# A change to a kernel

A Trainium2 kernel in raw Bass. Each change is traced through the code before it is run; then its result is given, and at the end why.

## The inputs

From the reference program:

~~~python
D_MODEL = 1024
BATCH = 1
SEQ = 256
DEPTH = 2
D_MIX = D_MODEL
SSD_INNER = D_MODEL // 2
SSD_HEAD_DIM = 64
SSD_HEADS = SSD_INNER // SSD_HEAD_DIM
SSD_GROUPS = 2
SSD_HEADS_PER_GROUP = SSD_HEADS // SSD_GROUPS
SSD_STATE = 64
SSD_CONV = 4
SSD_CHUNK = 128
SSD_CONV_DIM = SSD_INNER + 2 * SSD_GROUPS * SSD_STATE
DT_MIN = 0.001
DT_MAX = 0.1
MLA_HEADS = 4
MLA_Q_RANK = D_MODEL // 4
MLA_KV_RANK = D_MODEL // 8
MLA_NOPE = 64
MLA_ROPE = 32
MLA_V = 64
MLA_OUT = MLA_HEADS * MLA_V
MLA_SCALE = (MLA_NOPE + MLA_ROPE) ** -0.5
MLA_Q_BLOCK = 128
ROPE_THETA = 10000.0
GM_GROUPS = 4
GM_GROUP_DIM = 64
GM_WIDTH = GM_GROUPS * GM_GROUP_DIM
GM_CHUNK = 128
IN_SIZES = (SSD_INNER, SSD_INNER, SSD_GROUPS * SSD_STATE, SSD_GROUPS * SSD_STATE, SSD_HEADS,
            MLA_Q_RANK, MLA_KV_RANK, MLA_ROPE, GM_WIDTH, GM_WIDTH)
D_IN = sum(IN_SIZES)
D_FF = 2816
N_EXPERTS = 8
TOP_K = 2
DN_ALPHA = (2 * DEPTH) ** 0.25
DN_BETA = (8 * DEPTH) ** -0.25
LN_EPS = 1e-5
RMS_EPS = 1e-6
def setup_inputs(seed=0):
    out = dict(first_inputs(seed))
    for name, value in second_inputs(seed + 1).items():
        if name != "x":
            out[name + "_2"] = value
    return out
def setup_inputs(seed=0):
    import zlib
    import numpy as np
    out = dict(_drawn_inputs(seed))
    spreads = {}
    factors = {'ssd_conv_b': 3.813,
     'ssd_d': 4.956,
     'ssd_norm_w': 4.964,
     'mla_q_norm': 8.0,
     'mla_kv_norm': 8.0,
     'gm_ln_g': 8.0,
     'gm_ln_b': 8.0,
     'b_mod_2': 3.017,
     'norm_mix_2': 8.0,
     'moba_q_norm_2': 8.0,
     'moba_k_norm_2': 8.0,
     'moba_out_norm_2': 8.0,
     'diff_q_norm_2': 8.0,
     'diff_k_norm_2': 8.0,
     'diff_lambda_2': 4.617,
     'diff_subln_2': 8.0,
     'norm_ffn_2': 7.094}
    for name, (base, spread) in spreads.items():
        noise = np.random.default_rng([zlib.crc32(name.encode()), seed]).standard_normal(out[name].shape)
        drawn = base * np.exp(spread * noise) if base else spread * noise
        out[name] = __import__('jax').numpy.asarray(drawn.astype(out[name].dtype))
    for name, factor in factors.items():
        out[name] = (out[name] * factor).astype(out[name].dtype)
    return out
~~~

## The kernel

This version passes the check below. Parts that the changes do not touch are left out, as marked.

~~~python
from contextlib import ExitStack, nullcontext
import concourse.bass as bass
from concourse import mybir
F32 = mybir.dt.float32
I32 = mybir.dt.int32
F32R = mybir.dt.float32r
ALU = mybir.AluOpType
ACT = mybir.ActivationFunctionType
AXX = mybir.AxisListType.X
ALPHA = (2 * 2) ** 0.25
LAM_INIT = [0.2, 0.35550906759096926]
MLA_SCALE = 96 ** -0.5
NEG = -1e30
NS = 6
NH = 3
NG = 3
SLOT = 2048
C_ID, C_TRI, C_MASK, C_SM, C_IOTA, C_ROPE, C_INV, C_ONE = 0, 128, 256, 640, 768, 896, 960, 968
C_ALL = 1096
# ... lines 20 to 27 left out
    def last(self):
        return self.sem, self.n
class Counting:
    def wait_ge(self, sem, value):
        return self
    def then_inc(self, sem, by):
        return self
# ... lines 35 to 49 left out
        self.i, self.held = 0, [None] * len(self.tiles)
# ... lines 51 to 53 left out
        before, self.held[b] = self.held[b], key
        self.of_key[key] = self.tiles[b]
        return self.tiles[b], before
    def of(self, *key):
        return self.of_key.get(key, self.tiles[0])
def hybrid_kernel(nc, a, out):
    ctx = ExitStack()
    with ctx:
# ... lines 62 to 72 left out
        ring, ring_lo = zip(*[sb_over(f"ring{i}", [128, SLOT], f"ring_lo{i}") for i in range(NS)])
        ring_hi = [sb(f"ring_hi{i}", [128, SLOT], F32R) for i in range(NH)]
        X = sb("X", [128, 2, 1024])
# ... lines 76 to 78 left out
        YT, yl = sb_over("YT", [128, 8, 256], "yl")
        PT = sb("PT", [128, 4304])
        YK = sb("YK", [128, 2, 1024])
# ... lines 82 to 88 left out
        cst = sb("cst", [128, C_ALL])
        pA = sb("pA", [128, 82])
        pB = sb("pB", [128, 36])
# ... lines 92 to 94 left out
        csil = sb("csil", [128, 16])
        small = sb("small", [128, 2, 24])
# ... lines 97 to 100 left out
        dlam = PT[:, 0:512].rearrange("p (l c) -> p l c", l=2)
# ... lines 102 to 112 left out
        pos = sb("pos", [128, 2], I32)
# ... lines 114 to 120 left out
        sstat = sb("sstat", [128, 96])
        lam = sb("lam", [128, 4])
        bank = [ctx.enter_context(nc.psum_tensor(f"bank{i}", [128, 512], F32)) for i in range(8)]
        Y = [bank[0:2], bank[2:4]]
        R = Banks(bank[4:8])
        R2 = Banks(bank[1:4])
# ... lines 127 to 133 left out
        inv2 = cst[:, C_INV:C_INV + 8]
        ones = cst[:, C_ONE:C_ONE + 128]
        zc = PT[:, 0:1024].rearrange("p (t c) -> p t c", t=2)
        P1 = PT[:, 1024:2896].rearrange("p (t c) -> p t c", t=2)
        QKf = QK[:, :, :, :].rearrange("p a b c -> p (a b c)")
        qTm = QKf[0:96, 0:1024].rearrange("p (h c) -> p h c", h=4)
        kTm = QKf[0:96, 1024:2048].rearrange("p (h c) -> p h c", h=4)
# ... lines 141 to 146 left out
        xc = YTf[:, 0:6 * 259].rearrange("p (k c) -> p k c", k=6)
        xv = XNf[:, 0:1536].rearrange("p (k c) -> p k c", k=6)
        rows1 = QKf[:, 0:2048].rearrange("p (t c) -> p t c", t=2)
        xtok = YK[:, :, 0:512]
        xdt = YTf[:, 0:1024].rearrange("p (t c) -> p t c", t=2)
# ... lines 152 to 154 left out
        lat = P1[:, :, 8:392]
# ... lines 156 to 177 left out
        def stat(n, *name):
            if name not in columns:
                if column[0] + n > 256:
                    column[0] = 0
                columns[name] = st[:, column[0]:column[0] + n]
                column[0] += n
            return columns[name]
        def bc(v, shape):
            return v.to_broadcast(shape)
        def acc_of(j):
            return acc[:, 1024 * j:1024 * j + 1024]
        ED = [[v.rearrange("p (h l) -> p h l", h=8) for v in pair] for pair in ((gate[1][:, :], gate[2][:, :]), (acc_of(0), acc_of(1)))]
        plan, where = [], {}
        def block(key, *parts):
            where[key] = len(plan)
            plan.append((key, parts))
# ... lines 194 to 201 left out
        def mods(*which):
            return [(("mod", m, j, p), (kview(2, 1024), krows(mod_src(m)[256 * p:256 * p + 256, 1024 * j:1024 * j + 1024])))
                    for m, j in which for p in range(4)]
# ... lines 205 to 207 left out
        def rowblocks(key, w):
            return [((*key, i), (kview(2, 1024), krows(w[256 * i:256 * i + 256, :]))) for i in ((2, 3, 0, 1) if key[0] == "wout" else range(4))]
# ... lines 210 to 233 left out
        def weave(main, extra, lead=2, tail=1):
            res, e = [], 0
            for i, b in enumerate(main):
                res.append(b)
                upto = min(len(extra), max(0, -(-(i + 1 - lead) * len(extra) // (len(main) - lead - tail))))
                res += extra[e:upto]
                e = upto
            return res
        def put_blocks(blocks):
            for b in blocks:
# ... lines 244 to 251 stand in the diff
        put_blocks(weave(moe_blocks(), mods((4, 2)), 6, 6))
        IN_MOE = [(4, 2)]
        for l in range(2):
            win2 = [(("win2", l, i), (kview(8, 256), krows(a["w_in_2"][l][:, 256 * i:256 * i + 256]))) for i in range(12)]
# ... lines 256 to 262 stand in the diff
        STAGE = [("win", 0, 1280), ("ffn", 0, "w1", 0), ("win", 1, 1280), ("moe", 0, "w13", 0, 0),
                 ("win2", 0, 0), ("ffn2", 0, "w1", 0), ("win2", 1, 0), ("ffn2", 1, "w1", 0)]
        END = [("wout", 0, 1), ("ffn", 0, "w2", 10), ("wout", 1, 1), ("moe", 0, "w13", 0, 0),
               ("wout2", 0, 3), ("ffn2", 0, "w2", 10), ("wout2", 1, 3), ("ffn2", 1, "w2", 10)]
# ... lines 267 to 274 stand in the diff
                if j == 2:
# ... lines 276 to 289 left out
        main, many, few = Signals("main"), Signals("many"), Signals("few")
        s_acc, s_pool, s_drain = signal("acc"), signal("pool"), [signal("drain_" + e) for e in ("pe", "act", "dve")]
        s_ring = [signal(f"ring{i}", 16) for i in range(NS)]
        s_c2, s_cst, s_x, s_pa, s_pb, s_pd, s_sm, s_ang = (signal(n, 16) for n in ("c2", "cst", "x", "pa", "pb", "pd", "sm", "ang"))
# ... lines 294 to 296 left out
        signals = [*main.all(), *many.all(), *few.all(), s_acc, s_pool, *s_drain, *s_ring, s_c2, s_cst, s_x, s_pa, s_pb, s_pd,
                   s_sm, s_ang, *s_rows.values(), s_ws, s_mla, s_out, *s_bias]
        counting = [True]
        def at(*name):
            if counting[0]:
                return main.act.sem, 0
            return when[name]
        def home(s, i):
# ... lines 305 to 310 stand in the diff
            for k in range(i + 2, i + look + 1):
                if k >= len(split) or (split[k][0:2] != split[i][0:2] and split[k][0] in ("win", "ffn", "win2", "ffn2")):
                    return min(k - 1, len(split) - 1)
            return min(i + look, len(split) - 1, moe0 + EARLY - 1 if i < moe0 else len(split))
        def tensor_program(pe):
# ... lines 316 to 321 left out
            def psum2(*key):
                ps, before = R2.take(key)
                if before is not None:
                    pe.wait_ge(*at("free", *before))
                return ps
# ... lines 327 to 334 left out
            def gemv(key):
                _, m, j, p = key
                w, ps = ring[where[key] % NS][:, :].rearrange("p (k c) -> p k c", k=2), Y[0][j]
                R.of_key["sum", m, j] = ps
                pe.wait_ge(*at("c silu"))
                pe.wait_ge(*at("arrived", where[key]))
                for k in range(2):
                    col = 2 * p + k + (0 if m < 4 else 8)
# ... lines 343 to 348 stand in the diff
                for i in range(8):
                    x = pe.matmul(ps[:, i:i + 1], v[:, 128 * i:128 * i + 128], ones[:, 0:1], start=False, stop=i == 7)
# ... lines 351 to 356 stand in the diff
                        pe.wait_ge(*at("acc", m, j))
                        for i in range(8):
                            x = pe.matmul(ps[:, i:i + 1], v[:, 128 * i:128 * i + 128], ones[:, 0:1], start=True, stop=True)
                        x.then_inc(*main.small(("sum", m, j)))
# ... lines 361 to 377 left out
            def out_block(name, l, i, y_free, first):
                summed(turn_of[name, l, i])
                pe.wait_ge(*at("y", name, l, i))
                if first:
                    for z in y_free:
                        pe.wait_ge(*at(*z))
                for t in range(2):
                    x = out_products(name, l, i, t, first, False)
                x.then_inc(*main.prod(("use", "main", (name, l, i))))
# ... lines 387 to 491 left out
            def mixer1(l, m):
# ... lines 493 to 540 left out
                def heads_turned():
                    for src, nm, ready in ((Qtok, "qT", "roped q"), (Ktok, "kT", "k tokens")):
                        for hp in range(2):
                            ps = psum(*M, nm, hp)
                            if hp == 0:
                                pe.wait_ge(*at(*M, ready))
                                if nm == "kT":
                                    pe.wait_ge(*at(*M, "kv tokens"))
                            for i in range(4):
                                h, t = 2 * hp + i // 2, i % 2
                                x = pe.transpose(ps[0:96, 128 * i:128 * i + 128], src[:, t, h, :], ident)
                            x.then_inc(*main.turn((*M, nm, "turned", hp)))
# ... lines 553 to 606 left out
                def spatial_weights():
# ... lines 608 to 611 left out
                    x.then_inc(*main.turn((*M, "ws turned")))
                def spatial():
                    ps = psum(*M, "gm")
                    pe.wait_ge(*at(*M, "wsT"))
                    pe.wait_ge(*at(*M, "gv", 1))
                    for c in range(2):
# ... lines 618 to 630 stand in the diff
                token_block(1792, 256)
                mla = attention((*M, "mla"), mla_heads(l))
                next(mla)
# ... lines 634 to 648 left out
                across_chunks()
                next(mla)
# ... lines 651 to 659 stand in the diff
                M = ("m2", l)
# ... lines 661 to 742 left out
            def moe_all():
                y_free = [("r", 2, t, h) for t in range(2) for h in range(2)]
                for e in range(8):
                    swiglu(many, ("moe", e), 3, y_free)
                    y_free = [("many", e, "kept", t, h) for t in range(2) for h in range(2)]
# ... lines 748 to 823 left out
            pe.wait_ge(*at("cst"))
            pe.wait_ge(*at("c rows"))
# ... lines 826 to 835 stand in the diff
            first_sum(1)
            pe.wait_ge(*at("pA rows"))
            x = pe.transpose(Y[1][1][:, 0:82], prmA[0:82, :], ident[0:82, 0:82])
            x.then_inc(*main.turn(("pA turned",)))
            pe.wait_ge(*at("pB rows"))
            pe.wait_ge(*at("pD"))
            x = pe.transpose(Y[1][0][:, 0:36], prmB[0:36, :], ident[0:36, 0:36])
            x.then_inc(*main.turn(("pB turned",)))
# ... lines 844 to 905 left out
        def scalar_program(act):
            done = [0]
            def high_halves(s, upto):
                while done[0] <= upto:
# ... lines 910 to 919 left out
                    act.activation(ring_hi[i % NH][:, 0:z], ring[n % NS][:, 0:z], ACT.Copy).then_inc(*s.hi(("hi", home(s, i), i)))
                    done[0] += 1
            def sd(name, ss):
                act.wait_ge(*at(*name, "var"))
                act.activation(ss, ss, ACT.Sqrt).then_inc(*main.act((*name, "sd")))
            def summed(place):
                for m, j in sums.get(place, []):
                    if j == 2:
                        for h in range(2):
# ... lines 929 to 935 stand in the diff
                act.activation(warm[:, :], ones[:, 0:1], ACT.Sqrt)
# ... lines 937 to 964 left out
            def mixed(M, steps, scale):
                for kk in steps:
                    if kk < 2:
                        act.wait_ge(*at(*M, "yT", "turned", kk))
                        ps = R.of(*M, "yT", kk)
                        for i in range(2):
                            x = act.activation(YT[:, 2 * kk + i, :], ps[:, 256 * i:256 * i + 256], ACT.Copy, scale=scale(2 * kk + i))
                            x.then_inc(*main.act())
                        main.act.when[("free", *M, "yT", kk)] = main.act.last()
                        act.wait_ge(*main.act.last())
                    else:
                        act.wait_ge(*at(*M, "yT", 2 * kk + 1))
                    act.activation(hh[:, 2 * kk:2 * kk + 2, :], YT[:, 2 * kk:2 * kk + 2, :], ACT.Copy).then_inc(*main.act((*M, "yh", kk)))
# ... lines 978 to 1028 left out
            def mixer1(l, m):
                M = ("m1", l)
                pc = 41 * l
                def token_block(c0, n):
# ... lines 1033 to 1036 left out
                    if c0 < 512:
                        act.activation(zc[:, :, c0:c0 + n], pv, ACT.Copy).then_inc(*main.act((*M, "z", c0), ("free", *M, "token", c0)))
                    else:
                        act.activation(P1[:, :, c0 - 1280:c0 - 1280 + n], pv, ACT.Copy).then_inc(*main.act((*M, "p1", c0), ("free", *M, "token", c0)))
                def feature_block(c0):
                    high_halves(main, ahead(turn_of["win", l, c0]))
                    summed(turn_of["win", l, c0])
                    ch = (c0 - 512) // 128
                    act.wait_ge(*at(*M, "feature", c0))
# ... lines 1046 to 1055 stand in the diff
                    for j, (k0, nk) in enumerate(((0, 2), (2, 1))):
                        act.wait_ge(*at(*M, "lat turned", j))
                        if j == 0 and l == 0:
                            act.wait_ge(*at("pA"))
# ... lines 1060 to 1065 left out
                def latents_projected():
                    for t in range(2):
                        act.wait_ge(*at(*M, "q", t))
                        ps = R.of(*M, "q", t)
                        act.activation(Qtok[:, t, :, :], ps[:, 0:384].rearrange("p (h c) -> p h c", h=4), ACT.Copy).then_inc(
                            *main.act((*M, "q tokens", t), ("free", *M, "q", t)))
                        act.wait_ge(*at(*M, "kv", t))
# ... lines 1073 to 1078 stand in the diff
                    act.wait_ge(*main.act.last())
                    act.activation(dt_, u_, ACT.Ln, bias=ones[:, 0:1]).then_inc(*main.act((*M, "ln")))
                    act.activation(sstat[:, 80:88], small[:, l, 8:16], ACT.Exp).then_inc(*main.act((*M, "rate")))
                def gates():
                    act.wait_ge(*main.act.last())
                    act.activation(G2[:, :, :], P1[:, :, 424:936], ACT.Gelu).then_inc(*main.act((*M, "gelu")))
# ... lines 1085 to 1108 left out
                def scale(kc):
                    return pA[:, pc + 30 + kc:pc + 31 + kc]
                def out_block(i):
                    high_halves(main, ahead(turn_of["wout", l, i]))
                    summed(turn_of["wout", l, i])
# ... lines 1114 to 1119 left out
                feature_block(768)
                latents_projected()
# ... lines 1122 to 1127 stand in the diff
                differences(1)
                next(mla)
# ... lines 1130 to 1137 left out
                next(mla)
                token_block(256, 256)
                next(mla)
# ... lines 1141 to 1149 stand in the diff
                out_block(1)
            def mixer2(l, m):
                M = ("m2", l)
                def project(i, dst, *waits):
# ... lines 1154 to 1160 left out
                def squares(gi):
                    act.wait_ge(*main.act.last())
                    if gi >= 2:
                        act.wait_ge(*at(*M, "roped", gi - 2))
                    s3 = qsq[:, 1024 * (gi % 2):1024 * (gi % 2) + 1024].rearrange("p (t c) -> p t c", t=2)
                    act.activation(s3, GB[:, gi % 2, :, :], ACT.Square).then_inc(*main.act((*M, "squares", gi)))
# ... lines 1167 to 1215 left out
                def scale(kc):
# ... lines 1217 to 1376 left out
        def vector_program(dve):
# ... lines 1378 to 1380 left out
            def settled():
                dve.wait_ge(*vec.last())
            def gemv(key):
                _, m, j, p = key
                w, v = ring[where[key] % NS][:, :].rearrange("p (k c) -> p k c", k=2), acc_of(j)
                if key == begins[m, j]:
                    dve.wait_ge(*at("bias", m, j))
                    if m == 0 and j == 0:
                        dve.wait_ge(*at("c silu"))
                dve.wait_ge(*at("arrived", where[key]))
                for k in range(2):
                    col = 2 * p + k + (0 if m < 4 else 8)
                    if key != begins[m, j] or k:
                        dve.wait_ge(*s_acc.last())
                    x = dve.scalar_tensor_tensor(v, w[:, k, :], csil[:, col:col + 1], v, ALU.mult, ALU.add)
                    x.then_inc(*s_acc(("mod used", m, j, p), ("acc", m, j)))
# ... lines 1397 to 1490 left out
            def mixed(M, steps, name, l, evac):
                for kk in steps:
                    if kk >= 2:
                        dve.wait_ge(*at(*M, "yT", "turned", kk))
                        ps = R.of(*M, "yT", kk)
                        for i in range(2):
                            x = evac(YT[:, 2 * kk + i, :], ps[:, 256 * i:256 * i + 256])
                            x.then_inc(*vec((*M, "yT", 2 * kk + i), ("free", *M, "yT", kk)))
                    z = slice(2 * kk, 2 * kk + 2)
                    dve.wait_ge(*at(*M, "yh", kk))
                    dve.tensor_tensor(yl[:, z, :], YT[:, z, :], hh[:, z, :].bitcast(F32), ALU.subtract).then_inc(*vec(("y", name, l, kk)))
# ... lines 1502 to 1515 left out
            def boundary(m, y_of, ready):
                def rows(t, h):
# ... lines 1518 to 1583 left out
                            dve.tensor_scalar(r[1], r[1], heads[i]["lam"], None, ALU.mult).then_inc(*vec())
# ... lines 1585 to 1598 left out
            def mixer1(l, m):
                M = ("m1", l)
                pc = 41 * l
# ... lines 1602 to 1604 left out
                def block(name, i):
                    low_halves(main, ahead(turn_of[name, l, i]))
                    summed(turn_of[name, l, i])
# ... lines 1608 to 1630 stand in the diff
                    for t in range(2):
                        dve.tensor_scalar(lat[:, t, 0:256], P1[:, t, 8:264], ssq[:, t:t + 1], None, ALU.mult)
                        x = dve.tensor_scalar(lat[:, t, 256:384], P1[:, t, 264:392], sskv[:, t:t + 1], None, ALU.mult)
                    x.then_inc(*vec((*M, "lat")))
                def roped():
# ... lines 1636 to 1644 left out
                    for t in range(2):
                        x = dve.tensor_copy(Ktok[:, t, :, 64:96], bc(P1[:, t, 392:424].unsqueeze(1), [128, 4, 32]))
# ... lines 1647 to 1657 stand in the diff
                    dve.wait_ge(*at(*M, "p1", 1280))
                    dve.tensor_tensor(v1_, P1[:, :, 0:8], bc(small[:, l, 0:8].unsqueeze(1), [128, 2, 8]), ALU.add).then_inc(*vec())
# ... lines 1660 to 1752 left out
                def across_chunks():
                    dve.wait_ge(*at(*M, "ecs"))
                    for g in range(2):
# ... lines 1756 to 1758 left out
                        dve.tensor_tensor(h4(xdt[:, 0, 256 * g:256 * g + 256]), h4(R.of(*M, "yo", g)[:, 0:256]), bc(ecs()[:, 4 * g:4 * g + 4].unsqueeze(2), [128, 4, 64]), ALU.mult).then_inc(
                            *vec(("free", *M, "yo", g)))
                    settled()
                    dve.tensor_tensor(xtok[:, 1, :], xtok[:, 1, :], xdt[:, 0, :], ALU.add).then_inc(*vec())
# ... lines 1763 to 1780 stand in the diff
                block("win", 1536)
# ... lines 1782 to 1792 left out
                mla = attention((*M, "mla"), mla_heads(l), MLA_SCALE)
# ... lines 1794 to 1811 left out
                across_chunks()
# ... lines 1813 to 1823 stand in the diff
                M = ("m2", l)
                def block(name, i):
                    summed(turn_of[name, l, i])
                    low_halves(main, ahead(turn_of[name, l, i]))
                def sums_of_squares(gi):
                    sq = qsq[:, 1024 * (gi % 2):1024 * (gi % 2) + 1024].rearrange("p (t h d) -> p t h d", t=2, h=8)
                    ss = stat(16, *M, "qk", gi)
                    dve.wait_ge(*at(*M, "squares", gi))
                    dve.tensor_reduce(ss.rearrange("p (t h) -> p t h", t=2), sq, AXX, ALU.add).then_inc(*vec())
                def normed(gi):
                    ss = stat(16, *M, "qk", gi)
# ... lines 1835 to 1854 left out
                def group_norm(name, c0, nh, scratch):
# ... lines 1856 to 1859 left out
                    ss = stat(2 * nh, *M, name + " ss")
# ... lines 1861 to 1873 left out
                def evac(dst, src):
                    return dve.tensor_scalar(dst, src, pB[:, 18 * l + 17:18 * l + 18], 1.0 - LAM_INIT[l], ALU.mult, ALU.mult)
# ... lines 1876 to 1958 left out
                dve.tensor_tensor(posm, ps[:, 0:16].rearrange("p (t c) -> p t c", t=2), picked, ALU.mult).then_inc(*vec(("free", "places")))
# ... lines 1960 to 1988 left out
            def moe_picked():
# ... lines 1990 to 2056 left out
                for j in range(89):
# ... lines 2058 to 2060 left out
                        turn(j - 1)
                    if j:
# ... lines 2063 to 2109 stand in the diff
            for t in range(2):
                spread(0, t, X, lambda t, h: ("x",))
            for t in range(2):
                normalized(0, t, X)
# ... lines 2114 to 2120 stand in the diff
                gemv(mods_left.pop(0))
# ... lines 2122 to 2149 left out
            begun, summed_up = done[0], (list(mods_left), s_acc.n)
# ... lines 2151 to 2180 left out
        def gpsimd_program(pool):
            def row(dst, src, landed):
                pool.dma_start(dst, src.partition_broadcast(128)).then_inc(*landed)
            def bias(m, *js):
                for j in js:
# ... lines 2186 to 2190 left out
                    src = a["ada_b"][m // 2, m % 2] if m < 4 else a["b_mod_2"][(m - 4) // 2, 3072 * (m % 2):3072 * (m % 2) + 3072]
# ... lines 2192 to 2203 left out
            def edges(l):
# ... lines 2205 to 2210 stand in the diff
                ln_rows(2 * l + 1, YK, a["post_ln_g"][l, 0], a["post_ln_b"][l, 0])
                pool.wait_ge(*at("Y", "wout", l, 1))
                ln_rows(2 * l + 2, YTr if l else rows1, a["post_ln_g"][l, 1], a["post_ln_b"][l, 1])
            pool.dma_start(pos[:, :], a["positions_2"][0].rearrange("(t p) -> p t", p=128), allow_slow_non_contiguous=True).then_inc(*s_ang())
# ... lines 2215 to 2220 stand in the diff
                row(small[:, l, 0:8], a["ssd_dt_bias"][l], s_sm())
                row(small[:, l, 8:16], a["ssd_a_log"][l], s_sm())
# ... lines 2223 to 2225 left out
            pool.dma_start(rtr[:, :, :], krows(a["moe_router"][0])).then_inc(*s_sm(("small",), ("router rows",)))
# ... lines 2227 to 2248 left out
        def sync_program(sp):
            def load(s, n):
                key, parts = plan[n]
                if n >= NS:
                    old = plan[n - NS][0]
# ... lines 2254 to 2260 stand in the diff
            sp.dma_start(cst[:, :], a["cst"]).then_inc(*s_cst(("cst",)))
            sp.dma_start(X[:, :, :], a["x"][0].rearrange("(t p) n -> p t n", p=128)).then_inc(*s_x(("x",)))
            for n in range(NS):
                load(main, n)
            def rows(tile, landed, r0, src):
                sp.dma_start(tile[r0:r0 + src.shape[0], 0:src.shape[1]], src).then_inc(*landed)
# ... lines 2267 to 2306 left out
        def _(e):
            sync_program(nc.sync)
        @blk.gpsimd
        def _(e):
            gpsimd_program(nc.gpsimd)
        @blk.scalar
        def _(e):
            scalar_program(nc.scalar)
        @blk.vector
        def _(e):
            vector_program(nc.vector)
        @blk.tensor
        def _(e):
# ... lines 2320 to 2326 left out
def _constants():
# ... lines 2328 to 2338 left out
    for t in range(2):
        ang = ((np.arange(128, dtype=np.float32) + 128 * t)[:, None] * inv[None, :]).astype(np.float32)
# ... lines 2341 to 2360 left out
~~~

## The check

Each version is built for the chip and then run in the instruction-level simulator with its race detector on. The run must end, and the outputs must be finite and agree with the reference within bounds. A version can fail by a data race, a semaphore race, a deadlock, NaN or inf, wrong values, a read of memory that it has not written, or a refusal by the build. The simulator fills memory that was never written with NaN and refuses most reads of bytes that still belong to an earlier tile.

## Change 1, to the kernel above

~~~diff
--- before.py
+++ after.py
@@ -244,8 +244,13 @@
                 block(*b)
         first_mods, first_win = mods((0, 0), (0, 1)), win_blocks(0)
         put_blocks(first_mods[:6] + first_win[:1] + first_mods[6:])
-        put_blocks(weave(first_win[1:] + rowblocks(("wout", 0), a["w_out"][0]), mods((0, 2), (1, 0), (1, 1)), 1))
-        ON_PE = [("mod", 0, 0, 0), ("mod", 0, 1, 0)]
+        own, next_ = mods((0, 2)), mods((1, 0), (1, 1))
+        for i, n in enumerate((0, 1, 1, 1, 1, 2, 2)):
+            put_blocks(first_win[1 + i:2 + i] + own[i:i + 1] + next_[:n])
+            next_ = next_[n:]
+        put_blocks(first_win[8:] + rowblocks(("wout", 0), a["w_out"][0]))
+        ON_PE = [("mod", 0, 0, 0), ("mod", 0, 1, 0)] + [("mod", 0, 2, p) for p in range(4)]
+        WHOLE = [("wout", l, i) for l in range(2) for i in (2, 3)]
         put_blocks(weave(ffn_blocks(("ffn", 0), a["ffn_w1"][0], a["ffn_w3"][0], a["ffn_w2"][0]),
                          mods((1, 2), (2, 0), (2, 1), (2, 2), (3, 0), (3, 1), (4, 0), (4, 1))))
         put_blocks(weave(win_blocks(1) + rowblocks(("wout", 1), a["w_out"][1]), mods((3, 2))))
@@ -256,7 +261,7 @@
             put_blocks(weave(win2, mods((5, 0), (5, 1)) if l == 0 else []) + rowblocks(("wout2", l), a["w_out_2"][l]))
             put_blocks(weave(ffn_blocks(("ffn2", l), a["w_gate_2"][l], a["w_up_2"][l], a["w_down_2"][l]),
                              mods((5, 2), (6, 0), (6, 1), (6, 2), (7, 0), (7, 1), (7, 2)) if l == 0 else []))
-        split = [key for key, _ in plan if key[0] != "mod"]
+        split = [key for key, _ in plan if key[0] != "mod" and key not in WHOLE]
         turn_of = {key: i for i, key in enumerate(split)}
         moe0, moe1 = turn_of["moe", 0, "w13", 0, 0], turn_of["moe", 7, "w2", 10]
         EARLY = 2
@@ -267,8 +272,11 @@
         sums = {}
         for m in range(8):
             for j in range(3):
+                if (m, j) == (0, 2):
+                    sums[turn_of["win", 0, 1024]] = [(0, 2)]
+                    continue
                 n = where["mod", m, j, 3]
-                i = 2 + next((turn_of[k] for k, _ in plan[n:] if k[0] != "mod"), len(split))
+                i = 2 + next((turn_of[k] for k, _ in plan[n:] if k in turn_of), len(split))
                 while i < len(split) and split[i][2] == "w3":
                     i += 1
                 need, place = turn_of[STAGE[m]], (m, "start")
@@ -305,6 +313,8 @@
             return s.part if moe0 + EARLY <= i <= moe1 else "main"
         def used_in(s, i):
             return s.part if moe0 <= i <= moe1 else "main"
+        def use_of(s, key):
+            return "use", "main" if key in WHOLE else used_in(s, turn_of[key]), key
         def tile_of(i):
             return ring_hi[i % NH], ring_lo[where[split[i]] % NS]
         def ahead(i, look=2):
@@ -343,6 +353,23 @@
                     for i in range(8):
                         x = pe.matmul(ps[:, i:i + 1], w[:, k, 128 * i:128 * i + 128], csil[:, col:col + 1], start=p == 0 and k == 0 and i == 0, stop=False)
                 x.then_inc(*main.prod(("mod used", m, j, p)))
+            def first_gate(p):
+                key = "mod", 0, 2, p
+                w = ring[where[key] % NS][:, :].rearrange("p (k c) -> p k c", k=2)
+                for h in range(2):
+                    if p == 0:
+                        psum2("gatesum", 0, h)
+                pe.wait_ge(*at("arrived", where[key]))
+                for k in range(2):
+                    for h in range(2):
+                        x = pe.matmul(R2.of("gatesum", 0, h)[:, :], bc(csil[:, 2 * p + k:2 * p + k + 1], [128, 128]), w[:, k, 512 * h:512 * h + 512],
+                                      start=p == 0 and k == 0, stop=False)
+                x.then_inc(*main.prod(("mod used", 0, 2, p)))
+                if p == 3:
+                    pe.wait_ge(*at("bias", 0, 2))
+                    for h in range(2):
+                        x = pe.matmul(R2.of("gatesum", 0, h)[:, :], ones, acc_of(2)[:, 512 * h:512 * h + 512], start=False, stop=True)
+                        x.then_inc(*main.small(("gatesum", 0, h), ("sum", 0, 2)))
             def first_sum(j):
                 ps, v = Y[0][j], acc_of(j)
                 pe.wait_ge(*at("acc", 0, j))
@@ -351,6 +378,8 @@
                 x.then_inc(*main.small(("sum", 0, j)))
             def summed(place):
                 for m, j in sums.get(place, []):
+                    if (m, j) == (0, 2):
+                        continue
                     v = acc_of(j)
                     if j < 2:
                         ps = psum("sum", m, j)
@@ -618,13 +647,33 @@
                         for g in range(4):
                             x = pe.matmul(ps[:, 256 * c + 64 * g:256 * c + 64 * g + 64], wsT[:, g, :], G2[:, c, 256 + 64 * g:320 + 64 * g], start=True, stop=True)
                     x.then_inc(*main.small((*M, "gm")))
+                def whole_block(i, y_free, first):
+                    key = "wout", l, i
+                    w = ring[where[key] % NS]
+                    pe.wait_ge(*at("arrived", where[key]))
+                    pe.wait_ge(*at("y", *key))
+                    for z in y_free:
+                        pe.wait_ge(*at(*z))
+                    for t in range(2):
+                        for k in range(2):
+                            for h in range(2):
+                                c = 1024 * k + 512 * h
+                                x = pe.matmul(Y[t][h][:, :], YT[:, 2 * i + k, 128 * t:128 * t + 128], w[:, c:c + 512], start=first and k == 0, stop=False)
+                    x.then_inc(*main.prod(("use", "main", key)))
+                def gate_block(p):
+                    if l == 0:
+                        first_gate(p)
                 token_block(1280, 256)
                 token_block(1536, 256)
+                gate_block(0)
                 feature_block(512)
+                gate_block(1)
                 latents_turned()
                 feature_block(768)
+                gate_block(2)
                 latents_projected()
                 feature_block(1024)
+                gate_block(3)
                 decays()
                 differences(0)
                 heads_turned()
@@ -651,9 +700,9 @@
                 spatial()
                 late = [[(*M, "mla"), (*M, "gated")]] * 2
                 to_features((*M, "yT"), YK, late, range(2, 4))
-                out_block("wout", l, 2, [(*M, "mla")] + [("free", *key) for key in R2.held if key], True)
+                whole_block(2, [(*M, "mla")] + [("free", *key) for key in R2.held if key], True)
                 R2.start()
-                out_block("wout", l, 3, [], False)
+                whole_block(3, [], False)
                 to_features((*M, "yT"), YK, [[(*M, "ssd")]] * 2, range(2))
                 last_blocks("wout", l, 0, 1)
             def mixer2(l, m):
@@ -826,10 +875,10 @@
             ps = psum("c")
             x = pe.transpose(ps[:, 0:16], prmC[0:16, :], ident[0:16, 0:16])
             x.then_inc(*main.turn(("c turned",)))
+            gemv(ON_PE[0])
             pe.wait_ge(*at("pD rows"))
             x = pe.transpose(Y[1][0][:, 0:80], prmD[0:80, :], ident[0:80, 0:80])
             x.then_inc(*main.turn(("pD turned",)))
-            gemv(ON_PE[0])
             to_features(("h", 0), XN, [[("xn", 0, 0)], [("xn", 0, 1)]])
             gemv(ON_PE[1])
             first_sum(0)
@@ -929,7 +978,7 @@
                             act.wait_ge(*at("gatesum", m, h))
                             if h == 0 and m >= NG:
                                 act.wait_ge(*at("r", m - NG, 1, 1))
-                            ps = R.of("gatesum", m, h)
+                            ps = R2.of("gatesum", 0, h) if m == 0 else R.of("gatesum", m, h)
                             act.activation(gate[m % NG][:, 512 * h:512 * h + 512], ps[:, :], ACT.Identity, bias=(ones[:, 0:1] if m < 4 else 0.0)).then_inc(
                                 *main.act(("gate", m, h), ("free", "gatesum", m, h)))
             def roots_next():
@@ -1046,10 +1095,24 @@
                     ps = R.of(*M, "feature", c0)
                     act.activation(xc[:, ch:ch + 2, 3:259], ps[:, :].rearrange("p (k c) -> p k c", k=2), ACT.Copy).then_inc(
                         *main.act((*M, "xc", ch), ("free", *M, "feature", c0)))
+                    if c0 == 512:
+                        act.wait_ge(*at(*M, "edges"))
+                        act.wait_ge(*at("x", m, 1))
+                        act.wait_ge(*at("pA"))
+                    act.wait_ge(*main.act.last())
+                    for k in (ch, ch + 1):
+                        act.activation(xv[:, k, :], xc[:, k, 0:256], ACT.Identity, bias=pA[:, pc + 24 + k:pc + 25 + k], scale=pA[:, pc + k:pc + k + 1]).then_inc(
+                            *main.act((*M, "conv begun", k)))
                     for k in (ch, ch + 1):
                         act.wait_ge(*at(*M, "conv", k))
                         act.activation(xv[:, k, :], xv[:, k, :], ACT.Silu).then_inc(*main.act((*M, "xv", k)))
                 def latents():
+                    act.wait_ge(*main.act.last())
+                    for c0, n, s0 in ((8, 256, 88), (264, 128, 90)):
+                        for t in range(2):
+                            x = act.activation(PT[:, 2896 + 256 * t:2896 + 256 * t + n], P1[:, t, c0:c0 + n], ACT.Square, accum_out=sstat[:, s0 + t:s0 + t + 1])
+                            x.then_inc(*main.act((*M, "lat squares")))
+                            act.wait_ge(*main.act.last())
                     sd((*M, "q lat"), sstat[:, 88:90])
                     sd((*M, "kv lat"), sstat[:, 90:92])
                 def latents_turned():
@@ -1073,6 +1136,24 @@
                         kvv = R.of(*M, "kv", t)[:, :].rearrange("p (h c) -> p h c", h=4)
                         act.activation(Ktok[:, t, :, 0:64], kvv[:, :, 0:64], ACT.Copy).then_inc(*main.act())
                         act.activation(Vtok[:, t, :, :], kvv[:, :, 64:128], ACT.Copy).then_inc(*main.act((*M, "kv tokens"), ("free", *M, "kv", t)))
+                def heads_turned():
+                    for nm, dst in (("qT", qTm), ("kT", kTm)):
+                        act.wait_ge(*at(*M, nm, "turned", 1))
+                        act.activation(dst[:, 2:4, :], R.of(*M, nm, 1)[0:96, :].rearrange("p (h c) -> p h c", h=2), ACT.Copy).then_inc(
+                            *main.act((*M, nm, 1), ("free", *M, nm, 1)))
+                def squares():
+                    ss = stat(4, *M, "ssd")
+                    act.wait_ge(*at(*M, "gated y"))
+                    for t in range(2):
+                        for g in range(2):
+                            c = slice(256 * g, 256 * g + 256)
+                            x = act.activation(xdt[:, t, c], xtok[:, t, c], ACT.Square, accum_out=ss[:, 2 * t + g:2 * t + g + 1])
+                    x.then_inc(*main.act((*M, "ssd squares")))
+                def late_features():
+                    act.wait_ge(*at(*M, "yT", "turned", 3))
+                    for i in range(2):
+                        x = act.activation(YT[:, 6 + i, :], R.of(*M, "yT", 3)[:, 256 * i:256 * i + 256], ACT.Copy)
+                    x.then_inc(*main.act(("y", "wout", l, 3), ("free", *M, "yT", 3)))
                 def time_steps():
                     act.wait_ge(*at(*M, "-|v|"))
                     act.activation(u_, u_, ACT.Exp).then_inc(*main.act((*M, "u")))
@@ -1122,6 +1203,7 @@
                 feature_block(1024)
                 decays()
                 differences(0)
+                heads_turned()
                 token_block(1792, 256)
                 mla = attention((*M, "mla"), mla_heads(l), MLA_SCALE)
                 next(mla)
@@ -1141,9 +1223,8 @@
                 next(mla)
                 act.wait_ge(*at(*M, "z", 256))
                 act.activation(zc, zc, ACT.Silu).then_inc(*main.act((*M, "z silu")))
-                mixed(M, range(2, 4), scale)
-                out_block(2)
-                out_block(3)
+                late_features()
+                squares()
                 sd((*M, "ssd"), stat(4, *M, "ssd"))
                 mixed(M, range(2), scale)
                 out_block(0)
@@ -1608,23 +1689,17 @@
                 def feature_block(c0):
                     block("win", c0)
                     ch = (c0 - 512) // 128
-                    dve.wait_ge(*at(*M, "xc", ch))
-                    dve.wait_ge(*at(*M, "edges"))
                     for k in (ch, ch + 1):
+                        dve.wait_ge(*at(*M, "conv begun", k))
                         def col(j):
                             return pA[:, pc + 6 * j + k:pc + 6 * j + k + 1]
-                        dve.tensor_scalar(xv[:, k, :], xc[:, k, 0:256], col(0), col(4), ALU.mult, ALU.add).then_inc(*vec())
                         for j in range(1, 4):
-                            settled()
+                            if j > 1:
+                                settled()
                             dve.scalar_tensor_tensor(xv[:, k, :], xc[:, k, j:j + 256], col(j), xv[:, k, :], ALU.mult, ALU.add).then_inc(*vec((*M, "conv", k)))
                 def latents():
-                    sq = PT[:, 2896:3664].rearrange("p (t c) -> p t c", t=2)
                     ssq, sskv = sstat[:, 88:90], sstat[:, 90:92]
-                    dve.wait_ge(*at(*M, "p1", 1536))
-                    dve.tensor_tensor(sq, P1[:, :, 8:392], P1[:, :, 8:392], ALU.mult).then_inc(*vec())
-                    settled()
-                    dve.tensor_reduce(ssq, sq[:, :, 0:256], AXX, ALU.add)
-                    dve.tensor_reduce(sskv, sq[:, :, 256:384], AXX, ALU.add).then_inc(*vec())
+                    dve.wait_ge(*at(*M, "lat squares"))
                     rstd((*M, "q lat"), ssq, 256, 1e-6)
                     rstd((*M, "kv lat"), sskv, 128, 1e-6)
                     settled()
@@ -1647,11 +1722,9 @@
                     x.then_inc(*vec((*M, "k tokens")))
                 def heads_turned():
                     for nm, dst in (("qT", qTm), ("kT", kTm)):
-                        for hp in range(2):
-                            dve.wait_ge(*at(*M, nm, "turned", hp))
-                            ps = R.of(*M, nm, hp)
-                            dve.tensor_copy(dst[:, 2 * hp:2 * hp + 2, :], ps[0:96, :].rearrange("p (h c) -> p h c", h=2)).then_inc(
-                                *vec((*M, nm, hp), ("free", *M, nm, hp)))
+                        dve.wait_ge(*at(*M, nm, "turned", 0))
+                        dve.tensor_copy(dst[:, 0:2, :], R.of(*M, nm, 0)[0:96, :].rearrange("p (h c) -> p h c", h=2)).then_inc(
+                            *vec((*M, nm, 0), ("free", *M, nm, 0)))
                 def time_steps():
                     if l == 0:
                         dve.wait_ge(*at("small"))
@@ -1763,18 +1836,18 @@
                 def outputs():
                     settled()
                     dve.wait_ge(*at(*M, "z silu"))
-                    dve.tensor_tensor(xtok[:, :, :], xtok[:, :, :], zc, ALU.mult).then_inc(*vec())
-                    settled()
-                    dve.tensor_tensor(xdt[:, :, :], xtok[:, :, :], xtok[:, :, :], ALU.mult).then_inc(*vec())
+                    dve.tensor_tensor(xtok[:, :, :], xtok[:, :, :], zc, ALU.mult).then_inc(*vec((*M, "gated y")))
                     ss = stat(4, *M, "ssd")
-                    settled()
-                    dve.tensor_reduce(ss, xdt[:, :, :].rearrange("p t (g d) -> p (t g) d", g=2), AXX, ALU.add).then_inc(*vec())
+                    dve.wait_ge(*at(*M, "ssd squares"))
                     rstd((*M, "ssd"), ss, 256, 1e-6)
                     settled()
                     dve.tensor_tensor(YK[:, :, 0:512].rearrange("p t (g d) -> p t g d", g=2), xtok[:, :, :].rearrange("p t (g d) -> p t g d", g=2),
                                       bc(ss.rearrange("p (t g) -> p t g", t=2).unsqueeze(3), [128, 2, 2, 256]), ALU.mult).then_inc(*vec((*M, "ssd")))
-                def evac(dst, src):
-                    return dve.tensor_copy(dst, src)
+                def late_features():
+                    dve.wait_ge(*at(*M, "yT", "turned", 2))
+                    for i in range(2):
+                        x = dve.tensor_copy(YT[:, 4 + i, :], R.of(*M, "yT", 2)[:, 256 * i:256 * i + 256])
+                    x.then_inc(*vec(("y", "wout", l, 2), ("free", *M, "yT", 2)))
                 block("win", 1280)
                 layer_rows(m, rows1, (0,))
                 time_steps()
@@ -1813,11 +1886,9 @@
                 next(mla)
                 attended()
                 spatial()
-                mixed(M, range(2, 4), "wout", l, evac)
-                block("wout", 2)
+                late_features()
                 outputs()
-                block("wout", 3)
-                mixed(M, range(2), "wout", l, evac)
+                mixed(M, range(2), "wout", l, None)
                 block("wout", 0)
                 block("wout", 1)
             def mixer2(l, m):
@@ -2063,47 +2134,6 @@
                         down(j - 1)
                 scatter(7, 0)
                 scatter(7, 1)
-            def angles():
-                ang, kk_, rr_ = (PT[:, 512 + 16 * i:528 + 16 * i].rearrange("p (t c) -> p t c", t=2) for i in range(3))
-                posf = PT[:, 572:574]
-                TWO_PI, MAGIC, PI = 6.283185307179586, 12582912.0, 3.1415925
-                C1, C2 = 6.28125, 0.0019350051879882812
-                dve.wait_ge(*at("angles' rows"))
-                dve.tensor_copy(posf[:, :], pos[:, :]).then_inc(*vec())
-                settled()
-                for t in range(2):
-                    x = dve.tensor_scalar(ang[:, t, :], inv2, posf[:, t:t + 1], None, ALU.mult)
-                x.then_inc(*vec())
-                settled()
-                dve.tensor_scalar(kk_[:, :, :], ang[:, :, :], 1.0 / TWO_PI, None, ALU.mult).then_inc(*vec())
-                settled()
-                dve.tensor_scalar(kk_[:, :, :], kk_[:, :, :], MAGIC, None, ALU.add).then_inc(*vec())
-                settled()
-                dve.tensor_scalar(kk_[:, :, :], kk_[:, :, :], MAGIC, None, ALU.subtract).then_inc(*vec())
-                for cc in (C1, C2, TWO_PI - C1 - C2):
-                    settled()
-                    dve.scalar_tensor_tensor(ang[:, :, :], kk_[:, :, :], -cc, ang[:, :, :], ALU.mult, ALU.add).then_inc(*vec())
-                settled()
-                dve.tensor_scalar(rr_[:, :, :], ang[:, :, :], -PI, PI, ALU.max, ALU.min).then_inc(*vec(("angles", 0)))
-                dve.tensor_scalar(ang[:, :, :], ang[:, :, :], TWO_PI / 4, None, ALU.add).then_inc(*vec())
-                settled()
-                dve.tensor_scalar(kk_[:, :, :], ang[:, :, :], PI, None, ALU.is_gt).then_inc(*vec())
-                settled()
-                dve.scalar_tensor_tensor(ang[:, :, :], kk_[:, :, :], -TWO_PI, ang[:, :, :], ALU.mult, ALU.add).then_inc(*vec())
-                settled()
-                dve.wait_ge(*at("sines"))
-                dve.tensor_scalar(rr_[:, :, :], ang[:, :, :], -PI, PI, ALU.max, ALU.min).then_inc(*vec(("angles", 1)))
-                for l in range(2):
-                    pr = PT[:, 640 + 128 * l:768 + 128 * l].rearrange("p (j d) -> p j d", j=2)
-                    dl = dlam[:, l, :].rearrange("p (j k d) -> p j k d", j=2, k=2)
-                    le = lam[:, 2:4] if l == 0 else posf[:, 0:2]
-                    dve.tensor_tensor(pr, dl[:, :, 0, :], dl[:, :, 1, :], ALU.mult).then_inc(*vec())
-                    settled()
-                    dve.tensor_reduce(le, pr, AXX, ALU.add).then_inc(*vec(("lambda sums", l)))
-                    dve.wait_ge(*at("lambda exp", l))
-                    dve.tensor_tensor(lam[:, l:l + 1], le[:, 0:1], le[:, 1:2], ALU.subtract).then_inc(*vec())
-                    settled()
-                    dve.tensor_scalar(lam[:, l:l + 1], lam[:, l:l + 1], LAM_INIT[l], None, ALU.add).then_inc(*vec(("lambda", l)))
             def parameters(nm, dst, ps):
                 dve.wait_ge(*at(nm + " turned"))
                 dve.tensor_copy(dst[:, :], ps).then_inc(*vec((nm,)))
@@ -2114,7 +2144,6 @@
             parameters("pD", pD, Y[1][0][:, 0:80])
             for _ in range(3):
                 gemv(mods_left.pop(0))
-            angles()
             gemv(mods_left.pop(0))
             low_halves(main, 0)
             for _ in range(2):
@@ -2205,6 +2234,54 @@
                 if l:
                     pool.wait_ge(*at("Y", "wout", 0, 1))
                 pool.memset(xc[:, :, 0:3], 0.0).then_inc(*s_pool(("m1", l, "edges")))
+            def angles():
+                ang, kk_, rr_ = (PT[:, 512 + 16 * i:528 + 16 * i].rearrange("p (t c) -> p t c", t=2) for i in range(3))
+                posf = PT[:, 572:574]
+                TWO_PI, MAGIC, PI = 6.283185307179586, 12582912.0, 3.1415925
+                C1, C2 = 6.28125, 0.0019350051879882812
+                pool.wait_ge(*at("angles' rows"))
+                pool.tensor_copy(posf[:, :], pos[:, :]).then_inc(*s_pool())
+                pool.wait_ge(*s_pool.last())
+                for t in range(2):
+                    x = pool.tensor_scalar(ang[:, t, :], inv2, posf[:, t:t + 1], None, ALU.mult)
+                x.then_inc(*s_pool())
+                pool.wait_ge(*s_pool.last())
+                pool.tensor_scalar(kk_[:, :, :], ang[:, :, :], 1.0 / TWO_PI, None, ALU.mult).then_inc(*s_pool())
+                pool.wait_ge(*s_pool.last())
+                pool.tensor_scalar(kk_[:, :, :], kk_[:, :, :], MAGIC, None, ALU.add).then_inc(*s_pool())
+                pool.wait_ge(*s_pool.last())
+                pool.tensor_scalar(kk_[:, :, :], kk_[:, :, :], MAGIC, None, ALU.subtract).then_inc(*s_pool())
+                for cc in (C1, C2, TWO_PI - C1 - C2):
+                    pool.wait_ge(*s_pool.last())
+                    pool.tensor_scalar(rr_[:, :, :], kk_[:, :, :], -cc, None, ALU.mult).then_inc(*s_pool())
+                    pool.wait_ge(*s_pool.last())
+                    pool.tensor_tensor(ang[:, :, :], ang[:, :, :], rr_[:, :, :], ALU.add).then_inc(*s_pool())
+                pool.wait_ge(*s_pool.last())
+                pool.tensor_scalar(rr_[:, :, :], ang[:, :, :], -PI, PI, ALU.max, ALU.min).then_inc(*s_pool(("angles", 0)))
+                pool.tensor_scalar(ang[:, :, :], ang[:, :, :], TWO_PI / 4, None, ALU.add).then_inc(*s_pool())
+                pool.wait_ge(*s_pool.last())
+                pool.tensor_scalar(kk_[:, :, :], ang[:, :, :], PI, None, ALU.is_gt).then_inc(*s_pool())
+                pool.wait_ge(*s_pool.last())
+                pool.tensor_scalar(kk_[:, :, :], kk_[:, :, :], -TWO_PI, None, ALU.mult).then_inc(*s_pool())
+                pool.wait_ge(*s_pool.last())
+                pool.tensor_tensor(ang[:, :, :], ang[:, :, :], kk_[:, :, :], ALU.add).then_inc(*s_pool())
+                pool.wait_ge(*s_pool.last())
+                pool.wait_ge(*at("sines"))
+                pool.tensor_scalar(rr_[:, :, :], ang[:, :, :], -PI, PI, ALU.max, ALU.min).then_inc(*s_pool(("angles", 1)))
+                for l in range(2):
+                    pr = PT[:, 640 + 128 * l:768 + 128 * l].rearrange("p (j d) -> p j d", j=2)
+                    dl = dlam[:, l, :].rearrange("p (j k d) -> p j k d", j=2, k=2)
+                    le = lam[:, 2:4] if l == 0 else posf[:, 0:2]
+                    pool.tensor_tensor(pr, dl[:, :, 0, :], dl[:, :, 1, :], ALU.mult).then_inc(*s_pool())
+                    for n in (32, 16, 8, 4, 2):
+                        pool.wait_ge(*s_pool.last())
+                        pool.tensor_tensor(pr[:, :, 0:n], pr[:, :, 0:n], pr[:, :, n:2 * n], ALU.add).then_inc(*s_pool())
+                    pool.wait_ge(*s_pool.last())
+                    pool.tensor_tensor(le.unsqueeze(2), pr[:, :, 0:1], pr[:, :, 1:2], ALU.add).then_inc(*s_pool(("lambda sums", l)))
+                    pool.wait_ge(*at("lambda exp", l))
+                    pool.tensor_tensor(lam[:, l:l + 1], le[:, 0:1], le[:, 1:2], ALU.subtract).then_inc(*s_pool())
+                    pool.wait_ge(*s_pool.last())
+                    pool.tensor_scalar(lam[:, l:l + 1], lam[:, l:l + 1], LAM_INIT[l], None, ALU.add).then_inc(*s_pool(("lambda", l)))
             def after_mixer1(l):
                 M = ("m1", l)
                 pool.wait_ge(*at(*M, "yT", "turned", 1))
@@ -2215,6 +2292,7 @@
             for l in range(2):
                 row(dlam[:, l, :], a["diff_lambda_2"][l].rearrange("j d -> (j d)"), s_ang(("angles' rows",)))
             bias(0, 0, 1, 2)
+            angles()
             pool.wait_ge(*at("arrived", where["mod", 0, 1, 3]))
             ln_rows(0, rows1, a["ln0_g"], a["ln0_b"])
             for l in range(2):
@@ -2254,7 +2332,7 @@
                     if old[0] == "mod":
                         sp.wait_ge(*at("mod used", *old[1:]))
                     else:
-                        sp.wait_ge(*at("use", used_in(s, turn_of[old]), old))
+                        sp.wait_ge(*at(*use_of(s, old)))
                 for view, src in parts:
                     sp.dma_start(view(ring[n % NS]), src).then_inc(*s_ring[n % NS](("arrived", n)))
             first, last = where["moe", 0, "w13", 0, 0] + NS, where["moe", 7, "w2", 10] + NS
~~~

### Trace

1. Hunks, in order.
- Plan: `mods((0, 2))` is placed block by block among the `win` blocks of layer 0. `ON_PE` gains ("mod",0,2,0..3). `WHOLE` names wout 2 and 3 of both layers.
- `split` drops WHOLE, and `sums` puts (0,2) at win 1024.
- `use_of` names the ring release for WHOLE keys.
- Tensor: `first_gate` accumulates into two R2 banks (R2 = bank 1..3). `summed` skips (0,2). `whole_block` multiplies fp32 YT by ring slots. `gemv(ON_PE[0])` moves ahead of the pD transpose.
- Scalar: the gate is read from R2 for m == 0. The first convolution tap, latent squares, half of heads_turned, ssd squares and late features arrive on this engine.
- Vector: the matching work goes, and `angles()` goes.
- Pool: `angles()` arrives, called after `bias(0, 0, 1, 2)`, counted on s_pool.
- Sync: the ring reuse wait goes through `use_of`.

2. Plan counts. `mods((1,0),(1,1))` gives 8 blocks, and 0+1+1+1+1+2+2 = 8, so all are placed. `own` has 4 blocks: i = 0..3 place them and i = 4..6 give empty slices. `first_win[1:8]` is placed by the loop and `first_win[8:]` after it. No block is lost or doubled.

3. Ring release. For a WHOLE key, `use_of` gives ("use","main",key). `whole_block` increments `main.prod(("use", "main", key))`, the same tuple. For other keys `used_in(s, turn_of[old])` is as before. For mod (0,2,p), `first_gate` registers ("mod used",0,2,p), the name the sync engine asks for. Does anything still look up `turn_of["wout", l, 2]`? The printed `block("wout", 2)` and `out_block(2)` calls are removed, and the old tensor calls are replaced.

4. `first_gate`, p = 0: `psum2` takes ("gatesum",0,0) and ("gatesum",0,1). The first matmul in each bank (k = 0) has start=True and k = 1 has False. At p = 1 and 2 all are False. At p = 3 the bias rows are added by `ones` against `acc_of(2)`, with stop=True, after `at("bias", 0, 2)`. Output is 512 fp32, one bank. Each half is in its own bank, so neither start clears the other's bits.
Scalar waits ("gatesum",0,h), reads `R2.of("gatesum", 0, h)` and registers ("free","gatesum",0,h). The next R2 taker waits on ("free", *before), the same tuple. That handoff closes.
Banks 1, 2 and 3 earlier held Y[0][1] (mod sums) and Y[1][0], Y[1][1] (pD, pB and pA transposes). Is the vector engine's read of pB done before the gate writes? The lines holding `parameters("pB", ...)` are left out, so this stays unsettled.

5. `whole_block`: for i = 2, `YT[:, 4+k, ...]` against `w[:, 1024*k + 512*h]`. The waits are ("arrived", n), ("y","wout",l,2) and those in `y_free`. Vector's `late_features` writes YT 4 and 5 and registers ("y","wout",l,2). Scalar writes 6 and 7 and registers ("y","wout",l,3). start is `first and k == 0`, once per bank for i = 2, and never for i = 3. This is consistent.

6. Convolution. Scalar writes xc, then waits `main.act.last()`, and for c0 == 512 also edges, ("x", m, 1) and pA, before writing xv from columns 0:256. Columns 0:3 are the pool memset, which the edges wait covers. Vector waits "conv begun" per k, then taps 1, 2, 3 with `settled()` from tap 2. The "conv" name is overwritten three times, so the last count is the one awaited. Bias column pc+24+k equals the old col(4). Closed by `dve.wait_ge(*at(*M, "conv begun", k))`.

7. Latent squares. Scalar wrote P1 itself and waits for its own last increment. Scratch PT 2896..3408 sits inside the old 2896..3664. Each of four activations is followed by a wait, so reuse of the scratch is ordered. Vector waits "lat squares" (the fourth count) before rstd and before overwriting lat.
ssd squares: xdt pieces and ss columns are disjoint, and the input is awaited by "gated y". Vector then waits "ssd squares".
heads_turned: pair 0 goes to vector and pair 1 to scalar, from separate banks with separate free names.

8. Pool `angles()`: engine and memory. All operands are views of PT, cst, pos and lam in SBUF; no PSUM. Each dependent pair has `pool.wait_ge(*s_pool.last())` between. The fold adds halves 32, 16, 8, 4, 2, then a final 1, covering 64 columns. posf at 572 is outside ang, kk_ and rr_ (512..560). Later, zc overwrites PT 0..1024 from scalar; that is ordered, because scalar first waits for edges, a later s_pool count than the last lambda.

9. `angles()`: who writes each operand, and what orders it?
- pos and dlam: loaded on s_ang, awaited by `pool.wait_ge(*at("angles' rows"))`.
- inv2: `inv2 = cst[:, C_INV:C_INV + 8]`. Its bytes come from `sp.dma_start(cst[:, :], a["cst"]).then_inc(*s_cst(("cst",)))`, on the sync queue with semaphore s_cst.
The read is `pool.tensor_scalar(ang[:, t, :], inv2, posf[:, t:t + 1], None, ALU.mult)`. Is there a pool wait on s_cst, or on something that follows from it? Waits in `angles()` before it are "angles' rows" and s_pool itself. Before the call come the pos DMA, the two dlam rows and `bias(0, 0, 1, 2)`. The wait on ("arrived", where["mod",0,1,3]) stands after the call.
Part of `bias` is left out, but what it visibly does is load bias rows.

10. Was the order there before? On vector, `angles()` came after `parameters("pD", ...)`, which waits "pD turned". That increment comes from a tensor transpose issued after `pe.wait_ge(*at("cst"))`. So vector inherited the cst landing through the tensor engine. Moving the body to Pool dropped that chain, and no printed line replaces it.

11. Could s_ang stand in for s_cst? These are different DMAs, issued by Pool and by sync. The Trainium skill's DMA page says nothing orders DMAs across the 16 engines and that the completion semaphore is the ordering available. So the landing of pos and dlam says nothing about cst. The DMA write of cst columns 960..968 and Pool's read of them are unordered.

12. Deadlock: Pool waits "sines" and "lambda exp" from scalar, which wait the s_pool names registered earlier in the same body. The scalar lines are left out, but no printed line closes a cycle.

13. Weighing. The unordered read of inv2 on Pool against the cst load holds on every schedule as far as the printed lines go, and is met very early. Should the data be late, the same read would see unwritten bytes, but the missing order itself is the fault the race detector would name. The pB bank question is only possible. The forecast is a data race on cst, unless an omitted line of Pool's helpers waits for it.

Verdict before the run: it fails with a data race (chance of passing: 14 in 100).

### Result

The version failed with a data race.

~~~text
RaceCondition: Single-core race (core 0)
READ(cst) without proper synchronization with prior op WRITE(cst) that updates s_cst to 16, but this READ only waited on s_cst >= 0. The prior op is SDMA packets on HWDGE queue of SP (qSPDynamicHW) engines 0,1,2,3,4,5,6,7,8,9,10,11,12,13,14,15 (#0 on engine 0).
Prior Instruction I-65 :  SP DMACopy out=[dt.float32@cst_set:[[1096, 128], [1, 1096]]] in=[dt.float32@in_cst_dram_set:[[1096, 128], [1, 1096]]] queue=qSPDynamicHW mode=Copy oob_is_err=True cce_op=AluOpType.bypass single_packet=False ant_dge_precooked=True  update:S[s_cst]+=16
Current Instruction I-2034 :  PL TensorScalarPtr wait:S[s_pool]>=4 out=[dt.float32@PT_set+512:[[4304, 128], [1, 8]]] in=[dt.float32@cst_set+960:[[1096, 128], [1, 8]], dt.float32@PT_set+572:[[4304, 128], [1, 1]]] op0=AluOpType.mult reverse0=False op1=AluOpType.bypass reverse1=False apply_transpose=False is_tensor_scalar_addr=False is_scalar_tensor_tensor=False is_tensor_tensor_scan=False negate_second_output=False 
~~~

## Trying a fix

Steps 9 to 11 found this fault. I-65 is the sync load that raises s_cst to 16; I-2034 is Pool's multiply reading `inv2` at cst+960, having waited only for s_pool >= 4. Pool needs its own wait for cst ahead of that multiply.

~~~diff
--- before.py
+++ after.py
@@ -2241,4 +2241,5 @@
                 C1, C2 = 6.28125, 0.0019350051879882812
                 pool.wait_ge(*at("angles' rows"))
+                pool.wait_ge(*at("cst"))
                 pool.tensor_copy(posf[:, :], pos[:, :]).then_inc(*s_pool())
                 pool.wait_ge(*s_pool.last())
~~~

The new wait holds Pool until s_cst reaches 16, so the cst load is ordered before every read of `inv2`. The sync engine issues that load ahead of its first ring loads, so the wait should close no cycle. The first message may have hidden a later fault: the pB bank that the gate sums reuse, or a name in a left-out line. Vector's first lambda use likely follows the `edges` count through scalar. Passing is more likely than not. Chance of passing: 77 in 100.

The patched version failed with a data race.

~~~text
PsumBankConflict: PSUM bank conflict (core 0): PE WRITE(bank2) and the earlier DVE READ(bank2) both use PSUM bank 2, partitions 0-31, and nothing orders them: the earlier instruction is DVE instruction #42 and engine PE is only synchronized with DVE instructions through #39. Two engines may not access one 2048-byte PSUM bank within the same 32-partition quadrant at the same time, reads included and whether or not their bytes overlap (here partitions 0-127 on DVE and 0-127 on PE): the bank is one single-ported RAM per partition and the hardware does not arbitrate. On trn2 the NEFF runs to completion and NRT reports TRAINIUM_NC_ERROR_TYPE_PSUM_COLLISION (NRT_EXEC_COMPLETED_WITH_ERR, code 1004), a colliding read can return corrupted data and a colliding Activation or DVE write is mostly dropped; measured for every pairing of a PE write, an Activation read or write and a DVE read or write in one block, clean across quadrants and across banks. Order the two with a semaphore wait, or put them on different banks. (neuron-cc's scheduler fences such pairs, in a pass concourse does not run; Ti
~~~

### A second try, on top of the first

The first fault is gone: cst is no longer named, and a second one that it hid now shows. PE writes bank 2 while DVE instruction #42 may still read it; PE is ordered only behind #39. The message is cut at its end. `R2 = Banks(bank[1:4])`, so the key ("gatesum", 0, 1) likely takes bank 2, which is `Y[1][0]`. The transpose counted as "pB turned" writes `Y[1][0][:, 0:36]`, and vector's `parameters` evacuates such a tile, so #42 is likely that copy. `psum2` waits only for an earlier R2 holder; the first take has none. Change 1's `first_gate` set it off by using R2 this early. PE must wait for vector's count named "pB" before the gate's first matmul. Bank 1 comes first in that loop and drew no message.

~~~diff
--- before.py
+++ after.py
@@ -360,4 +360,6 @@
                     if p == 0:
                         psum2("gatesum", 0, h)
+                if p == 0:
+                    pe.wait_ge(*at("pB"))
                 pe.wait_ge(*at("arrived", where[key]))
                 for k in range(2):
~~~

`parameters` registers (nm,) on the copy out of PSUM, so the wait covers the read of bank 2 before both gate banks are written. The matching call is left out, so its name and place are only likely. If it stands in vector's opening part, it needs nothing from the gate and no cycle arises. If it stands behind feature block 512, the wait would deadlock. A further bank conflict or race hidden until now is the other risk. Chance of passing: 76 in 100.

The patched version passed the check.

The run confirms both waits in the simulator; the patched version was not run on a chip. The patch cures both faults and keeps all that the change moved. Taking #42 for the pB copy was a guess at left-out lines; the pass shows that the count "pB" exists and that waiting for it orders the read, not which copy it was. The gate's products into bank 1 now wait for it too.

## Why change 1 failed

The deciding rule for `cst` is on the Trainium skill's DMA page: nothing orders DMAs across the 16 engines, and only the full completion increment says that the data has landed. Before the change the vector engine had this order through "pD turned", behind PE's wait for `cst`.

The second fault has its rule in the Trainium skill's PSUM page: two different engines may not access one bank in the same 32-partition quadrant at once, reads included, and the hardware does not arbitrate. `Banks` remembers only its own earlier holders, so the first take of a tile asks for no wait, although bank 2 had served as `Y[1][0]`. Before the change the printed tensor code put no gate sums of (0, 2) there. The count "pB" now orders the vector engine's read before the gate's first matmul.

A chip could likewise read stale frequencies; whether it would in this timing is not run.

The trace in hindsight. The forecast was right about the first fault. Steps 9 and 10 decided it, and step 11 named the right rule.

Step 4's question about the banks under the gate sums was the right one: the second run found an unordered vector read of bank 2. Step 13 weighed it as "only possible". That the read is the pB copy rests on unprinted code.

Step 8 is false in "Each dependent pair has `pool.wait_ge(*s_pool.last())` between": the `rr_` write named ("angles", 0) reads `ang`, and the next line overwrites `ang` with no wait between. Step 6 is false in "overwritten three times": "conv" is registered for j = 1, 2, 3, so it is overwritten twice.

The first result settles that the left-out part of `bias` gave Pool no wait on `s_cst`. The pass shows that the scalar lines of step 12 close no cycle.

To carry over. When a body moves to another engine, list each buffer it reads and find, on the new engine, a wait that follows from that buffer's own load. The old engine may have had the order only through another engine's wait. When a PSUM bank gets a new first user, look for every other engine's last access, read or write, under its other names: an allocator that tracks only its own holders will not wait for it.
